# A change to a kernel

A Trainium2 kernel in raw Bass. Each change is traced through the code before it is run; then its result is given, and at the end why.

## The inputs

From the reference program:

~~~python
D_MODEL = 2048
BATCH = 1
SEQ = 1024
DEPTH = 1
D_MIX = D_MODEL
D_CONV = D_MIX // 2
CONV_GROUPS = 8
CONV_WIDTH = 31
D_SSD = D_MIX - D_CONV
SSD_HEAD_DIM = 64
SSD_HEADS = D_SSD // SSD_HEAD_DIM
SSD_GROUPS = 2
SSD_STATE = 128
SSD_CONV_WIDTH = 4
SSD_CHUNK = 128
SSD_XBC = D_SSD + 2 * SSD_GROUPS * SSD_STATE
D_IN_TOTAL = 2 * D_CONV + D_SSD + SSD_XBC + SSD_HEADS
N_EXPERTS = 32
N_EXPERT_GROUPS = 8
EXPERTS_PER_GROUP = N_EXPERTS // N_EXPERT_GROUPS
TOP_K = 2
D_EXPERT = 512
MOE_BLOCK = 128
EPS = 1e-6
kernel_name = "hymba_conformer_ssd_grouped_moe_adaln"
_drawn_inputs = setup_inputs
def setup_inputs(seed: int = 0) -> dict:
    key = jax.random.key(seed)
    ks = jax.random.split(key, 26)
    f32 = jnp.float32
    n = lambda k, s, sc: jax.random.normal(k, s, f32) * sc
    gn = SSD_GROUPS * SSD_STATE
    dt0 = jnp.exp(jax.random.uniform(ks[13], (DEPTH, SSD_HEADS), f32)
                  * (np.log(0.1) - np.log(1e-3)) + np.log(1e-3))
    return {
        "x": n(ks[0], (BATCH, SEQ, D_MODEL), 1.0),
        "c": n(ks[1], (BATCH, D_MODEL), 1.0),
        "w_mod": n(ks[2], (DEPTH, D_MODEL, 6 * D_MODEL), 0.5 * D_MODEL ** -0.5),
        "b_mod": n(ks[3], (DEPTH, 6 * D_MODEL), 0.02),
        "norm1_w": 1.0 + n(ks[4], (DEPTH, D_MODEL), 0.02),
        "w_in": n(ks[5], (DEPTH, D_MODEL, D_IN_TOTAL), D_MODEL ** -0.5),
        "conv_dw_w": n(ks[6], (DEPTH, CONV_WIDTH, D_CONV), CONV_WIDTH ** -0.5),
        "conv_dw_b": n(ks[7], (DEPTH, D_CONV), 0.02),
        "conv_ln_w": 1.0 + n(ks[8], (DEPTH, D_CONV), 0.02),
        "conv_ln_b": n(ks[9], (DEPTH, D_CONV), 0.02),
        "ssd_conv_w": n(ks[10], (DEPTH, SSD_CONV_WIDTH, SSD_XBC), SSD_CONV_WIDTH ** -0.5),
        "ssd_conv_b": n(ks[11], (DEPTH, SSD_XBC), 0.02),
        "a_log": jnp.log(jax.random.uniform(ks[12], (DEPTH, SSD_HEADS), f32, 1.0, 16.0)),
        "dt_bias": dt0 + jnp.log(-jnp.expm1(-dt0)),
        "d_skip": 1.0 + n(ks[14], (DEPTH, SSD_HEADS), 0.02),
        "ssd_norm_w": 1.0 + n(ks[15], (DEPTH, D_SSD), 0.02),
        "w_out": n(ks[16], (DEPTH, D_MIX, D_MODEL), D_MIX ** -0.5),
        "norm2_w": 1.0 + n(ks[17], (DEPTH, D_MODEL), 0.02),
        "w_router": n(ks[18], (D_MODEL, N_EXPERTS), D_MODEL ** -0.5),
        "router_bias": n(ks[19], (N_EXPERTS,), 0.01),
        "w_gate": n(ks[20], (DEPTH, N_EXPERTS, D_MODEL, D_EXPERT), D_MODEL ** -0.5),
        "w_up": n(ks[21], (DEPTH, N_EXPERTS, D_MODEL, D_EXPERT), D_MODEL ** -0.5),
        "w_down": n(ks[22], (DEPTH, N_EXPERTS, D_EXPERT, D_MODEL), D_EXPERT ** -0.5),
        "final_norm_w": 1.0 + n(ks[23], (D_MODEL,), 0.02),
    }
def setup_inputs(seed=0):
    import zlib
    import numpy as np
    out = dict(_drawn_inputs(seed))
    spreads = {}
    factors = {'norm1_w': 3.723,
     'conv_dw_b': 13.842,
     'conv_ln_w': 21.635,
     'conv_ln_b': 23.286,
     'ssd_conv_b': 10.229,
     'd_skip': 51.264,
     'ssd_norm_w': 18.681,
     'final_norm_w': 8.13,
     'norm2_w': 4.422}
    for name, (base, spread) in spreads.items():
        noise = np.random.default_rng([zlib.crc32(name.encode()), seed]).standard_normal(out[name].shape)
        drawn = base * np.exp(spread * noise) if base else spread * noise
        out[name] = __import__('jax').numpy.asarray(drawn.astype(out[name].dtype))
    for name, factor in factors.items():
        out[name] = (out[name] * factor).astype(out[name].dtype)
    return out
~~~

## The kernel

This version passes the check below. Parts that the changes do not touch are left out, as marked.

~~~python
from contextlib import ExitStack
import numpy as np
import concourse.bass as bass
from concourse import mybir
F32 = mybir.dt.float32
U32 = mybir.dt.uint32
I32 = mybir.dt.int32
F32R = mybir.dt.float32r
ALU = mybir.AluOpType
ACT = mybir.ActivationFunctionType
X = mybir.AxisListType.X
ds = bass.ds
P = 128
D = 2048
KT = D // P
SEQ = 1024
TT = SEQ // P
# ... lines 18 to 22 left out
XBC = DS + 4 * P
XT = XBC // P
# ... lines 25 to 27 left out
E = 32
G = 8
FE = 512
FT = FE // P
BLK = 64
EG = E // G
PACK, SHIFT = 4, 6
MAX_ITEMS = 2 * SEQ // BLK + E - 1
NI = MAX_ITEMS + 3
EPS = 1e-6
BIG = 1e30
V_TAP, V_CB, V_LNW, V_LNB, V_STAP, V_SB, V_SNW, V_D, NV = 0, 31, 32, 33, 34, 38, 39, 40, 41
class Order:
    def __init__(self, eng, sem, base=0):
        self.eng, self.sem, self.base, self.n = eng, sem, base, 0
# ... lines 43 to 46 left out
def hybrid_layer(nc, x, c, w_mod, b_mod, norm1_w, w_in, conv_dw_w, conv_dw_b, conv_ln_w, conv_ln_b,
# ... lines 48 to 52 left out
    def scratch(name, shape, dt=F32):
        return nc.dram_tensor(name, shape, dt, kind="Internal").ap()
    ycv_d = scratch("ycv_d", (CT, P, SEQ))
    zs_d = scratch("zs_d", (CT, P, SEQ))
    xbc_d = scratch("xbc_d", (XT, P, SEQ))
    cst_d = scratch("cst_d", (TT * H, P))
    modp_d = scratch("modp_d", (7, P, 1024))
    modr_d = scratch("modr_d", (2, D))
    modg_d = scratch("modg_d", (P, D // 2))
# ... lines 62 to 67 stand in the diff
        assert name not in sems
        sems[name] = nc.alloc_semaphore(name=name)
        return sems[name]
    def retire_semaphores():
        nc.clear_and_free_semaphores(list(sems.values()))
# ... lines 73 to 78 left out
    def bcast(v, n):
        return row_of(v).broadcast_to((P, n))
    with top:
        ps = top.enter_context(nc.psum_tensor("ps", [P, 8 * 512], F32))
        ident = sb(top, "ident", [P, P])
        ones = sb(top, "ones", [P, P])
        mean_at = nc.sbuf_base
        sb(top, "mean", [P, P])
        tri_at = nc.sbuf_base
        tri = sb(top, "tri", [P, P])
        tris = sb(top, "tris", [P, P])
        epsc = sb(top, "epsc", [P, 1])
        vecs_at = nc.sbuf_base
# ... lines 92 to 94 left out
        gw = sb(top, "gw", [P, TT, 2])
# ... lines 96 to 106 left out
        with ExitStack() as st:
# ... lines 108 to 227 left out
            def evacuate_x(eng, copy, j, done):
                for q in range(4):
                    eng.wait_ge(s_xtr, 4 * j + q + 1)
                    at = xt_bank(4 * j + q)
                    copy(hT[:, 4 * q:4 * q + 4, j * P:(j + 1) * P],
                         ps[:, at:at + 512].rearrange("p (a b) -> p a b", b=P)).then_inc(done, 1)
# ... lines 234 to 263 left out
            BANK_Y, BANK_O, BANK_X, BANK_C, BANK_T = 0, 1024, 2048, 3072, 3584
# ... lines 265 to 286 left out
            def ssd_sync(sp):
# ... lines 288 to 302 left out
                sp.wait_ge(s_xs, 16 * (XT - 1))
# ... lines 304 to 309 left out
                sp.wait_ge(s_xs, 16 * XT)
# ... lines 311 to 315 left out
                sp.wait_ge(s_cb, XT)
# ... lines 317 to 342 left out
            def pe_diag(pe, j):
# ... lines 344 to 347 left out
                for g in range(2):
                    pe.wait_ge(s_m, 2 * j + g + 1)
                    for q in range(4 * g, 4 * g + 4):
                        at = BANK_Y + q * P
# ... lines 352 to 379 left out
            def ssd_tensor(pe):
                pe.wait_ge(s_pad, XT)
# ... lines 382 to 399 left out
            def ssd_scalar(act):
# ... lines 401 to 425 left out
                def round_y(j, g):
                    act.wait_ge(s_ytr, 2 * j + g + 1)
                    act.activation(toks(0, g, j), tiles(ps[:, BANK_T:BANK_T + 512]), ACT.Copy).then_inc(s_hi, 1)
# ... lines 429 to 453 left out
            def ssd_vector(dve):
                def mask(j):
# ... lines 456 to 458 left out
                    dve.tensor_tensor(cbm[:], ps[:, BANK_C:BANK_C + 2 * P].rearrange("p (g l) -> p g l", g=2),
                                      tri[:, None, :].broadcast_to((P, 2, P)), ALU.mult).then_inc(s_cbm, 1)
                    dve.wait_ge(s_cbm, j + 1)
                    for g in range(2):
                        dve.wait_ge(s_ee, 2 * j + g + 1)
                        e = ee[:, j % 3, 8 * g:8 * g + 8, :]
                        dve.tensor_tensor(e, e, cbm[:, g:g + 1, :].broadcast_to((P, 8, P)), ALU.mult).then_inc(s_m, 1)
# ... lines 466 to 522 left out
            with nc.Block() as block:
                @block.sync
                def _(sp):
# ... lines 526 to 566 left out
                def _(pool):
                    pool.memset(vrow[:], 0.0).then_inc(s_vz, 1)
                    pool.memset(ident[:], 0.0).then_inc(s_const, 1)
                    pool.memset(ones[:], 1.0).then_inc(s_const, 1)
                    pool.memset(tri[:], 1.0).then_inc(s_const, 1)
                    pool.memset(tris[:], 1.0).then_inc(s_const, 1)
# ... lines 573 to 674 left out
                def _(pe):
# ... lines 676 to 690 left out
                    def mod_columns(part):
                        pe.wait_ge(s_mrow, part + 1)
                        for a in range(PT):
                            at = sum_bank(part) + 2 * a
                            last = pe.matmul(ps[:, at:at + 2], mrows[:, a * P:(a + 1) * P], pick[:], start=True, stop=True)
                        last.then_inc(s_mcol, 1)
                    for j in range(TT):
                        pe.wait_ge(s_xn, j + 1)
                        for q in range(4):
                            wait_xt_bank_free(pe, 4 * j + q - 6)
                            for a in range(4):
                                t = 4 * q + a
                                at = xt_bank(4 * j + q) + a * P
# ... lines 704 to 821 left out
                def _(act):
# ... lines 823 to 881 left out
                    act.activation(meanr[:], ones[:], ACT.Copy, scale=1.0 / P).then_inc(s_mr, 1)
# ... lines 883 to 905 left out
                    for i in range(1, NB):
# ... lines 907 to 938 left out
                        else:
                            act.wait_ge(s_cb, XT)
                            act.activation(xc[:, 0, xbc_tile(XT - 1), :], acc[:, 0:P], ACT.Silu).then_inc(s_x6, 1)
# ... lines 942 to 1042 left out
                def _(dve):
# ... lines 1044 to 1085 left out
                    dve.tensor_copy(vecs[:, :, 0:V_D], ps[:, 3584:3584 + XT * V_D].rearrange("p (a b) -> p a b", b=V_D)).then_inc(s_colv, 1)
# ... lines 1087 to 1152 left out
                    def cs_copies():
                        dve.wait_ge(s_cs0, 1)
                        flat = lambda a: a.rearrange("p j h -> p (j h)")
                        dve.tensor_copy(flat(dx[5]), ps[:, 3328:3456]).then_inc(s_csr, 1)
                        dve.tensor_copy(flat(dx[6]), ps[:, 3072:3200]).then_inc(s_csr, 1)
                        dve.tensor_copy(flat(dx[0]), ps[:, 3200:3328]).then_inc(s_csr, 1)
# ... lines 1159 to 1203 left out
        with ExitStack() as st:
# ... lines 1205 to 1214 left out
            assert nc.sbuf_base <= wro_at
            gslot_at = wro_at + 3 * 512 * 4
            gslot = nc.alloc_sbuf_tensor_at("gslot", [P, 2, 512], F32, offset=gslot_at)
            assert gslot_at + 2 * 512 * 4 <= 229368
            xb = nc.alloc_sbuf_tensor_at("xb", [P, TT // 2, D], F32, offset=ys_off)
            mod_in = nc.alloc_sbuf_tensor_at("mod_in", [P, 5, KT], F32, offset=mean_at)
            mod_scale = nc.alloc_sbuf_tensor_at("mod_scale", [P, 2, KT // 2], F32, offset=mean_at + 5 * KT * 4)
            mod_shift = nc.alloc_sbuf_tensor_at("mod_shift", [P, 2, KT // 2], F32, offset=mean_at + 6 * KT * 4)
            x1T = nc.alloc_sbuf_tensor_at("x1T", [P, D], F32, offset=yc_at + 12 * D)
            wr = nc.alloc_sbuf_tensor_at("wr", [P, KT, E], F32, offset=mslot_at)
            wrs = nc.alloc_sbuf_tensor_at("wrs", [P, KT, E], F32, offset=mslot_at + KT * E * 4)
            wrb = nc.alloc_sbuf_tensor_at("wrb", [P, KT, E], F32, offset=gslot_at)
            v_at = (vecs_at + 31) // 32 * 32
            sqj = nc.alloc_sbuf_tensor_at("sqj", [P, 512], mybir.dt.bfloat16, offset=v_at)
            lsb = nc.alloc_sbuf_tensor_at("lsb", [P, TT // 2, E], F32, offset=v_at + 1024)[:]
            lgt = nc.alloc_sbuf_tensor_at("lgt", [P, P], F32, offset=tri_at)
            lgl = nc.alloc_sbuf_tensor_at("lgl", [P, TT // 2, P], F32, offset=yc_at + 12 * D)
# ... lines 1232 to 1238 stand in the diff
            PIECES = 2 * HALF
            flat = lambda a: a.rearrange("p a b -> p (a b)")
            small = flat(da[:])
            ssq2, std2, rst2 = small[:, 0:TT], small[:, TT:2 * TT], small[:, 2 * TT:3 * TT]
            scol, bcol, crow = small[:, 32:32 + KT], small[:, 48:48 + KT], small[:, 64:64 + E]
            mcol = flat(dtt[:])
# ... lines 1245 to 1257 left out
            s_wor, s_wos, s_wou = sem("w_out_rounded"), sem("w_out_split"), sem("w_out_used")
# ... lines 1259 to 1271 left out
            KORD = list(range(CT, 2 * CT)) + list(range(CT))
# ... lines 1273 to 1308 left out
            def load(sp, o, m):
# ... lines 1310 to 1313 left out
                if m < 8:
                    half, t0 = k_tile(q, 0)
                    src = we_gu[kind][visit(o), half, :, t0:t0 + 4, :].rearrange("c t f -> c (t f)")
                    sp.dma_start(ring[:, s, :], src).then_inc(s_we[m], 16)
                else:
                    assert m % 2 == 0 and slot(o, m + 1) == s + 1
# ... lines 1320 to 1322 left out
            def place(name, shape, dt=F32, at=None):
                if at is None:
                    at = place_at[0]
                    place_at[0] += (int(np.prod(shape[1:])) * 4 + 31) // 32 * 32
                return nc.alloc_sbuf_tensor_at(name, shape, dt, offset=ys_off + at)
            KB = 1024
            ring = place("ring", [P, NSLOT, D], F32, 0)
# ... lines 1330 to 1339 stand in the diff
            place_at[0] = NSLOT * 8 * KB
            gix, gws, grs = place("gix", [P, NI], U32), place("gws", [P, NI]), place("grs", [P, NI])
            tix, oixc, pace = place("tix", [P, 1], U32), place("oixc", [P, 1], U32), place("pace", [P, 1])
# ... lines 1343 to 1348 stand in the diff
            pace2 = nc.alloc_sbuf_tensor_at("pace2", [P, 1], F32, offset=tri_at + 480)
            assert NI * 4 <= 384
            TEMP_END = NSLOT * 8 + 17
            g2row = place("g2row", [P, HALF_ROW], F32, TEMP_END * KB)
            xrow = place("xrow", [P, HALF_ROW], F32, (TEMP_END + 4) * KB)
            xT_at = place_at[0]
            xT = place("xT", [P, KT // 2, 2, BLK])
            orow = place("orow", [P, HALF_ROW])
            gsl, hb = place("gsl", [P, FE // 2]), place("hb", [P, FE // 2])
            hidT = place("hidT", [P, 2, 2, BLK])
            xs = place("xs", [P, HALF_ROW])
            assert place_at[0] <= TEMP_END * KB
            place_at[0] = xT_at
            def t3(name, a, b=None):
                return place(name, [P, a] if b is None else [P, a, b])
            def choice_tiles(half):
                big, group, row = [P, HT, E], [P, HT, G], [P, HT]
                names = [("sgm", big), ("sel", big), ("msk", big), ("wv", big), ("q1", group), ("q2", group), ("q3", group),
                         ("q4", group), ("gs", group), ("keep", group), ("r1", row), ("r2", row)]
                if half == 0:
                    names += [("oa", big), ("ob", big)]
# ... lines 1370 to 1393 stand in the diff
            s_its, o_p5 = sem("items_stored"), sem("p5_order")
            s_gp, s_g2 = sem("g2_partials_loaded"), sem("g2_summed")
# ... lines 1396 to 1401 stand in the diff
            s_dt = [sem(f"down_part_done{t}") for t in range(FT)]
            s_xm = sem("rows_scaled")
            s_xz, s_tix, s_oixc, s_xr2, s_xt2, s_xT = (
                sem("rows_zeroed"), sem("row_index_ready"), sem("out_index_ready"), sem("rows_loaded"),
# ... lines 1406 to 1417 left out
            BANK_ID, BANK_T = 1024, 2560
            def last_item(eng):
                return eng.value_load(nitems_d[0:1, 0:1], min_val=E - 1, max_val=MAX_ITEMS - 1)
            def item_before_last(eng):
                return eng.value_load(nitems_d[0:1, 3 + E // PACK:4 + E // PACK], min_val=E - 2, max_val=MAX_ITEMS - 2)
# ... lines 1423 to 1426 left out
            with nc.Block() as block:
# ... lines 1428 to 1436 left out
                def logits(pe, j, ts=range(KT), part=0):
                    pe.wait_ge(s_xe, group(j, ts[-1] // 4) + 1)
                    at = lcols(j, part)
# ... lines 1440 to 1443 left out
                def logit_parts(pe, j):
                    late = j >= HT
                    pe.wait_ge(s_xe, group(TT - 1, 2) + 1 if late else group(j, 3) + 1)
# ... lines 1447 to 1467 left out
                def block_end(eng, b, j):
                    if j < HT - 1:
                        eng.wait_ge(s_oa, (HT - 1) * b + j + 1)
                    else:
                        eng.wait_ge(s_wou, KT * (b + 1))
# ... lines 1473 to 1513 left out
                def _(sp):
                    for g in range(PIECES):
# ... lines 1516 to 1531 left out
                        if g == HALF + 2:
                            sp.wait_ge(s_wou, HALF)
# ... lines 1534 to 1536 left out
                    sp.wait_ge(s_wou, PIECES)
# ... lines 1538 to 1556 left out
                    sp.wait_ge(s_its, 16)
# ... lines 1558 to 1582 left out
                def _(pool):
# ... lines 1584 to 1588 left out
                    pool.wait_ge(s_wou, 3)
# ... lines 1590 to 1597 left out
                    for j in range(HT, TT):
                        pool.wait_ge(s_wou, HALF + 1 + 4 * (j - HT))
# ... lines 1600 to 1602 left out
                    for j in range(HT):
                        pool.wait_ge(s_wou, HALF + 16 + 4 * j)
                        pool.wait_ge(s_res, 12 + j + 1)
                        pool.dma_start(h2_d[j * P:(j + 1) * P, :], x1_tile(j)).then_inc(s_h2s[j], 16)
                        pool.dma_start(x1_d[j * P:(j + 1) * P, :], x1_tile(j)).then_inc(s_x1[j], 16)
                    pool.wait_ge(s_wou, HALF + 44)
                    pool.iota(i128[:], [[1, P]], base=0, channel_multiplier=0).then_inc(s_io, 1)
                    pool.iota(ip[:], [[0, 1]], base=0, channel_multiplier=1).then_inc(s_io, 1)
# ... lines 1611 to 1623 stand in the diff
                        pool.tensor_tensor(pace[:], ones[:, 0:1], ones[:, 0:1], ALU.mult)
                        pool.indirect_dma_start(out=xrow[:], out_offset=None, in_=h2_half,
                                                in_offset=bass.IndirectOffsetOnAxis(ap=tix[:], axis=0),
                                                bounds_check=x_rows, oob_is_err=False).then_inc(s_xr2, 16)
                    def scatter(i):
                        pool.wait_ge(s_or, i + 1)
                        pool.tensor_copy(oixc[:], gix[:, ds(i, 1)]).then_inc(s_oixc, 1)
                        pool.wait_ge(s_oixc, i + 1)
                        pool.tensor_tensor(pace[:], ones[:, 0:1], ones[:, 0:1], ALU.mult)
                        pool.indirect_dma_start(out=x1_half,
# ... lines 1634 to 1645 stand in the diff
                    for j in range(TT):
# ... lines 1647 to 1653 stand in the diff
                        scatter(i)
                    pool.wait_ge(s_xs, n + 2)
                    gather(n + 2, gix[:, ds(n + 2, 1)])
                    for j in range(TT):
                        pool.wait_ge(s_xf[j], 16)
# ... lines 1659 to 1664 left out
                    pool.tensor_tensor(pace2[:], ones[:, 0:1], ones[:, 0:1], ALU.mult)
                    pool.indirect_dma_start(out=prow, out_offset=None, in_=x1_d[:, :],
                                            in_offset=bass.IndirectOffsetOnAxis(ap=pix[:], axis=0),
                                            bounds_check=x_tokens, oob_is_err=False).then_inc(s_pr, 16)
# ... lines 1669 to 1671 left out
                    pool.indirect_dma_start(out=out[:, :], out_offset=bass.IndirectOffsetOnAxis(ap=pix[:], axis=0),
                                            in_=prow, in_offset=None,
                                            bounds_check=x_tokens, oob_is_err=False).then_inc(s_ps, 16)
                    pool.wait_ge(s_ps, 16)
                @block.tensor
                def _(pe):
                    for g in range(PIECES):
                        half, i, k, s = g // HALF, g % KT, KORD[g % KT], g % 3
# ... lines 1680 to 1693 left out
                        last.then_inc(s_wou, 1)
                        if g in SUMS:
# ... lines 1696 to 1701 left out
                            for q in range(2):
                                at = 2048 + 1024 * (c % 2) + 512 * q
# ... lines 1704 to 1709 left out
                        if g == HALF + 7:
                            pe.wait_ge(s_wrs, 2)
                            pe.matmul(ps[:, 3584:4096], ones[:], flat(wrb[:]), start=True, stop=True).then_inc(s_cm, 1)
# ... lines 1713 to 1723 left out
                        if g == HALF + 60:
# ... lines 1725 to 1733 left out
                    pe.wait_ge(s_of, 8 * HT)
                    for n in range(2):
                        for half in range(2):
                            c0 = HALF_ROW * half + 512 * n
                            last = pe.matmul(ps[BLK * half:BLK * half + BLK, BANK_G2 + 512 * n:BANK_G2 + 512 * n + 512],
# ... lines 1739 to 1759 stand in the diff
                    n_items = last_item(pe)
                    words = [packed_word(pe, 0)]
                    pe.wait_ge(s_ls, 2)
                    pe.wait_ge(s_g2, 2)
                    pe.wait_ge(s_xs, 1)
                    transpose_rows(pe, range(8))
                    begin = 0
                    for o in range(E):
                        if o % PACK == PACK - 2 and o + 2 < E:
                            words.append(packed_word(pe, o // PACK + 1))
# ... lines 1770 to 1780 left out
                def _(act):
# ... lines 1782 to 1797 left out
                    def std(half):
                        act.wait_ge(s_sq2, half + 1)
# ... lines 1800 to 1813 left out
                    def exp_logits(half):
                        act.wait_ge(s_ls, half + 1)
                        act.activation(rex[:, HT * half:HT * half + HT, :], lsum, ACT.Exp, scale=-1.0).then_inc(s_rex, 1)
                    for g in range(PIECES):
                        act.wait_ge(s_wo[g % 3], 16 * (g // 3) + 16)
                        if g >= 3:
                            act.wait_ge(s_wou, g - 2)
# ... lines 1821 to 1823 left out
                        if g == CT:
                            act.dma_start(biasr[:], row_of(router_bias).broadcast_to((P, E))).then_inc(s_bi, 16)
                        if 1 <= g <= CT:
                            round_y(g - 1)
                        for c in range(6):
# ... lines 1829 to 1834 left out
                            if c >= 2 and g == SUMS[c] + 4:
                                act.wait_ge(s_row, c + 1)
                                at = 2048 + 1024 * (c % 2)
                                act.activation(mslot[0:1, :], ps[0:1, at:at + 1024], ACT.Copy).then_inc(s_rc, 1)
# ... lines 1839 to 1847 left out
                        if g == HALF + 6:
# ... lines 1849 to 1859 left out
                        if g == HALF + 63:
                            act.wait_ge(s_ll, HT + 1)
                            act.activation(lgl[:].rearrange("p j m -> p (j m)"), ps[:, BANK_L:BANK_L + HT * P], ACT.Copy).then_inc(s_lc, 1)
                        if g - 3 in EARLIER_AT:
                            i2, b2 = EARLIER[EARLIER_AT.index(g - 3)]
# ... lines 1865 to 1870 stand in the diff
                            evacuate(HT + j - 1, 3)
                    evacuate(TT - 1, 3)
                    std(1)
                    exp_logits(1)
# ... lines 1875 to 1878 left out
                    act.wait_ge(s_tab, 1)
                    act.dma_start(nitems_d[:, :], nit[0:1, :]).then_inc(s_its, 16)
                    act.wait_ge(s_its, 16)
# ... lines 1882 to 1920 left out
                def _(dve):
# ... lines 1922 to 1959 left out
                    def columns():
                        dve.wait_ge(s_mct, 1)
                        at = lambda v: ps[:, 3072 + v * KT:3072 + (v + 1) * KT]
                        dve.tensor_copy(small[:, 96:112], at(2)).then_inc(s_col, 1)
                        dve.tensor_copy(small[:, 112:128], at(3)).then_inc(s_col, 1)
                        dve.wait_ge(s_col, 2)
                        dve.tensor_tensor(scol, at(0), small[:, 96:112], ALU.add).then_inc(s_col, 1)
                        dve.tensor_tensor(bcol, at(1), small[:, 112:128], ALU.add).then_inc(s_col, 1)
                        dve.wait_ge(s_col, 4)
                        dve.scalar_tensor_tensor(out=scol, in0=scol, scalar=1.0, in1=at(4), op0=ALU.add, op1=ALU.mult).then_inc(s_col, 1)
# ... lines 1970 to 1978 left out
                    def bias_logits(half):
                        n = 2 * half
                        dve.wait_ge(s_lg, (HT, 3 * HT)[half])
                        rst = rst2[:, HT * half:HT * half + HT][:, :, None].broadcast_to((P, HT, E))
                        at = lcols(HT * half)
# ... lines 1984 to 1987 left out
                        dve.wait_ge(s_lsa, half + 1)
                        if half == 0:
                            dve.tensor_tensor(lsum, lsum, crow[:, None, :].broadcast_to((P, HT, E)), ALU.add).then_inc(s_ls, 1)
# ... lines 1991 to 1996 left out
                        dve.tensor_tensor(lsum, lsum, crow[:, None, :].broadcast_to((P, HT, E)), ALU.add).then_inc(s_ls, 1)
                    def reduce_squares(half):
                        dve.wait_ge(s_sqp, 16 * half + 16)
                        dve.tensor_reduce(ssq2[:, HT * half:HT * half + HT], ssqp[:, HT * half:HT * half + HT, :], X,
                                          ALU.add).then_inc(s_sq2, 1)
                    def rstd(half):
                        dve.wait_ge(s_std2, half + 1)
                        dve.reciprocal(rst2[:, HT * half:HT * half + HT], std2[:, HT * half:HT * half + HT]).then_inc(s_rst2, 1)
                        dve.wait_ge(s_rst2, half + 1)
                    def expert_columns():
                        dve.wait_ge(s_mi, 80)
                        at = lambda v: mod_in[:, v, :].rearrange("c (h t) -> c h t", h=2)
                        dve.tensor_tensor(mod_scale[:], at(0), at(2), ALU.add).then_inc(s_mo, 1)
                        dve.tensor_tensor(mod_shift[:], at(1), at(3), ALU.add).then_inc(s_mo, 1)
                        dve.wait_ge(s_mo, 2)
                        dve.scalar_tensor_tensor(out=mod_scale[:], in0=mod_scale[:], scalar=1.0, in1=at(4),
                                                 op0=ALU.add, op1=ALU.mult).then_inc(s_mo, 1)
                    order = Order(dve, o_p5)
                    tt = lambda o, a, b, op: order(dve.tensor_tensor(o, a, b, op))
                    ts = lambda o, a, s1, s2, p0, p1=None: order(
# ... lines 2017 to 2029 stand in the diff
                        tt(q2, c4[0], c4[1], ALU.min)
                        tt(q3, c4[2], c4[3], ALU.max)
                        tt(q4, c4[2], c4[3], ALU.min)
                        tt(gs, q1, q3, ALU.max)
                        tt(q1, q1, q3, ALU.min)
# ... lines 2035 to 2040 stand in the diff
                        red(r1, keep, ALU.max)
                        tt(keep, keep, bc(r1, G), ALU.is_equal)
                    def masked(sel, msk, wv, keep, **_):
                        kb = keep[:, :, :, None].broadcast_to((P, HT, G, E // G))
                        by_group = lambda a: a.rearrange("p j (g c) -> p j g c", c=E // G)
                        ts(by_group(msk), kb, BIG, -BIG, ALU.mult, ALU.add)
                        tt(by_group(wv), by_group(sel), kb, ALU.mult)
                        tt(msk, msk, wv, ALU.add)
                    def take_best(k, msk, wv, oa, ob, r1, r2, **_):
                        o = oa if k == 1 else ob
                        red(r1, msk, ALU.max)
                        tt(wv, msk, bc(r1, E), ALU.is_equal)
                        tt(wv, wv, wE[:, None, :].broadcast_to((P, HT, E)), ALU.mult)
                        red(r2, wv, ALU.max)
                        tt(o, wv, bc(r2, E), ALU.is_equal)
                        if k == 1:
                            order(dve.scalar_tensor_tensor(out=msk, in0=o, scalar=-BIG, in1=msk, op0=ALU.mult, op1=ALU.add))
                    def weigh(half, sgm, wv, oa, ob, r1, **_):
                        w = gw[:, HT * half:HT * half + HT, :]
# ... lines 2060 to 2066 left out
                    for g in range(PIECES):
# ... lines 2068 to 2094 left out
                        if g == HALF + 4:
                            columns()
                        if g == HALF + 5:
                            reduce_squares(0)
                        if g == HALF + 6:
                            scale_router(0)
                        if g == HALF + 7:
                            rstd(0)
                            scale_router(1)
                        if g == HALF + 13:
                            logit_bias()
                        if g == HALF + 9:
# ... lines 2107 to 2168 stand in the diff
                    ROW, ITEM = range(2)
# ... lines 2170 to 2191 stand in the diff
                    dve.tensor_copy(grs[:], ps[:, BANK_T + NI:BANK_T + 2 * NI]).then_inc(s_gws, 1)
                    dve.tensor_copy(gws[:], ps[:, BANK_T:BANK_T + NI]).then_inc(s_gws, 1)
                    dve.wait_ge(s_gws, 2)
                    dve.wait_ge(s_its, 16)
                    n_items = item_before_last(dve)
                    def modulate_rows(j):
                        mods = lambda m, a: m[:, :, 4 * a:4 * a + 4].rearrange("c h t -> c t h")[:, :, :, None].broadcast_to((P, 4, 2, BLK))
# ... lines 2199 to 2240 left out
                    dve.tensor_copy(pix[0:BLK, :], tok[0:BLK, ds(n_items, 1)]).then_inc(s_pix, 1)
                    dve.tensor_copy(pix[BLK:P, :], tok[BLK:P, ds(n_items + 1, 1)]).then_inc(s_pix, 1)
# ... lines 2243 to 2276 left out
~~~

## The check

Each version is built for the chip and then run in the instruction-level simulator with its race detector on. The run must end, and the outputs must be finite and agree with the reference within bounds. A version can fail by a data race, a semaphore race, a deadlock, NaN or inf, wrong values, a read of memory that it has not written, or a refusal by the build. The simulator fills memory that was never written with NaN and refuses most reads of bytes that still belong to an earlier tile. The race detector takes semaphore waits and drains, with what follows from them, as order. Queue order serves between TensorE's matmuls and transposes, except in the row-tile case below; on another engine it does not order a compute instruction's write after an earlier compute instruction's read, whatever the distance. It also counts as data races, when nothing orders them, two engines on one PSUM bank and 32-partition quadrant, reads included; two matmuls from different row tiles of one tiling mode into one bank and quadrant; and two Pool instructions in which different Q7 cores both read or both write the same 16 partitions, the cores being counted from each operand's start partition. A wait on an engine's compute instruction covers its earlier compute instructions. Most reads of SBUF or PSUM bytes last written under another tensor's name are refused, padding included.

## Change 1, to the kernel above

~~~diff
--- before.py
+++ after.py
@@ -62,6 +62,7 @@
     x1_d = scratch("x1_d", (SEQ, D))
     h2_d = scratch("h2_d", (SEQ, D))
     nitems_d = scratch("nitems_d", (1, 4 + E // 4), I32)
+    bounds_d = scratch("bounds_d", (1, 2), I32)
     top = ExitStack()
     sems = {}
     def sem(name):
@@ -1232,7 +1233,10 @@
             fold = nc.alloc_sbuf_tensor_at("fold", [P, E], F32, offset=v_at + 1536)
             wE = nc.alloc_sbuf_tensor_at("wE", [P, E], F32, offset=v_at + 1664)
             w8 = nc.alloc_sbuf_tensor_at("w8", [P, G], F32, offset=v_at + 1792)
-            assert v_at + 1824 <= vecs_at + XT * NV * 4
+            bnd = nc.alloc_sbuf_tensor_at("bnd", [P, 2], I32, offset=v_at + 1824)
+            consts = nc.alloc_sbuf_tensor_at("consts", [P, 16], F32, offset=v_at + 1856)
+            fid, pside, pf, pw = consts[:, 0:TT], consts[:, TT:TT + 1], consts[:, TT + 1:TT + 2], consts[:, 12:12 + PACK]
+            assert v_at + 1920 <= vecs_at + XT * NV * 4
             BANK_L = 3072
             HT = TT // 2
             HALF = 4 * KT
@@ -1330,10 +1334,12 @@
             LAST_FREE = NP * (E - 1) - (NSLOT - NP)
             free_slot = [SLOT[(LAST_FREE + n) % NSLOT] for n in range(NSLOT - NP)]
             frow, prow, pjunk = ring[:, free_slot[8], :], ring[:, free_slot[9], :], ring[:, slot(E - 1, 0), :]
-            hot = place("hot", [P, 2 * TT, P], F32, 64 * KB)
+            same = place("same", [P, 2 * TT, NI], F32, 64 * KB)
+            hots = [place("hot0", [P, TT, BLK], F32, 69 * KB), place("hot1", [P, TT, BLK], F32, 93 * KB)]
             gp = place("gp", [P, D], F32, 72 * KB)
-            val = place("val", [P, 2 * TT, NI], F32, 80 * KB)
-            val2 = place("val2", [P, 2 * TT, 2, NI], F32, 85 * KB)
+            val2 = place("val2", [P, 2 * TT, 2, NI], F32, 80 * KB)
+            val = place("val", [P, 2 * TT, NI], F32, 88 * KB + 512)
+            assert 2 * TT * NI * 4 <= 4 * KB + 512
             i128 = place("i128", [P, P], I32, 94 * KB)
             ip = place("ip", [P, 1], I32, 95 * KB)
             iid = place("iid", [P, TT], I32, 95 * KB + 256)
@@ -1343,6 +1349,7 @@
             ssq3, rst3 = place("ssq3", [P, TT]), place("rst3", [P, TT])
             nit = place("nit", [P, 4 + E // 4], I32)
             tok = nc.alloc_sbuf_tensor_at("tok", [P, NI], U32, offset=tri_at)
+            f128 = nc.alloc_sbuf_tensor_at("f128", [P, P], F32, offset=tri_at)
             pix = nc.alloc_sbuf_tensor_at("pix", [P, 1], U32, offset=tri_at + 384)
             pssq = nc.alloc_sbuf_tensor_at("pssq", [P, 1], F32, offset=tri_at + 416)
             prst = nc.alloc_sbuf_tensor_at("prst", [P, 1], F32, offset=tri_at + 448)
@@ -1370,24 +1377,21 @@
                 return {n: place(f"{n}_{half}", shape)[:] for n, shape in names}
             place_at[0] = 64 * KB
             early = choice_tiles(0)
-            count = t3("count", P)
             assert place_at[0] <= 72 * KB
             place_at[0] = xT_at
             late = choice_tiles(1)
             o12 = place("o12", [P, 2, TT, E])
             late["oa"], late["ob"] = o12[:, 0, HT:TT, :], o12[:, 1, HT:TT, :]
-            ab, tp = t3("ab", TT, E), t3("tp", TT, E)
+            ab, tp = t3("ab", E, TT), t3("tp", TT, E)
+            carry, incl = t3("carry", E, TT), t3("incl", E, TT)
             wv2 = place("wv2", [P, 2, TT, E])
-            f128, fid = t3("f128", P), t3("fid", TT)
-            pf, pside = t3("pf", 1), t3("pside", 1)
-            i64, f64 = place("i64", [P, P], I32), t3("f64", P)
             cnt_i, nb_i = place("cnt_i", [P, E], I32), place("nb_i", [P, E], I32)
             nb, xinc, code, first = (t3(n, E) for n in ("nb", "xinc", "code", "first"))
             df = t3("df", 2, TT)
             ci = place("ci", [P, 2 * TT], I32)
             part_i = place("part_i", [P, 2, 2 * TT], I32)
             part = t3("part", 2, 2 * TT)
-            pw, pk4, pk = t3("pw", PACK), t3("pk4", E // 4, 4), t3("pk", E // 4)
+            pk4, pk = t3("pk4", E // 4, 4), t3("pk", E // 4)
             s_io, s_ab, s_pre, s_hot, s_ids, s_tab = (
                 sem("iotas_ready"), sem("choices_ready"), sem("prefix_done"),
                 sem("one_hots_ready"), sem("slot_ids_done"), sem("items_ready"))
@@ -1396,6 +1400,7 @@
             assert place_at[0] <= TEMP_END * KB and ys_off + (TEMP_END + 8) * KB <= 229368
             s_gb = sem("g2_bias_added")
             s_gix, s_gws = sem("row_indices_ready"), sem("row_weights_ready")
+            s_bnd, s_bds = sem("bounds_ready"), sem("bounds_stored")
             s_val, s_tbl, s_xs = sem("weight_one_hots_ready"), sem("weight_table_done"), sem("rows_normed")
             s_fr, s_xf = sem("final_w_loaded"), [sem(f"x1_reloaded{j}") for j in range(TT)]
             s_guq = [sem(f"gate_up_quarter_done{q}") for q in range(4)]
@@ -1611,13 +1616,15 @@
                     pool.iota(iid[:], [[P, TT]], base=0, channel_multiplier=1).then_inc(s_io, 1)
                     for j in range(HT, TT):
                         pool.wait_ge(s_res, 16 + 8 + j - HT + 1)
+                        pool.wait_ge(s_wou, HALF + 50 + j - HT)
                         pool.dma_start(h2_d[j * P:(j + 1) * P, 0:1536], x1_tile(j)[:, 0:1536]).then_inc(s_h2s[j], 16)
+                    for j in range(HT, TT):
+                        pool.wait_ge(s_wou, HALF + 54 + j - HT)
                         pool.dma_start(x1_d[j * P:(j + 1) * P, 0:1536], x1_tile(j)[:, 0:1536]).then_inc(s_x1[j], 16)
                     for j in range(HT, TT):
                         pool.wait_ge(s_res, 16 + 12 + j - HT + 1)
                         pool.dma_start(h2_d[j * P:(j + 1) * P, 1536:D], x1_tile(j)[:, 1536:D]).then_inc(s_h2s[j], 16)
                     pool.memset(xrow[:], 0.0).then_inc(s_xz, 1)
-                    pool.wait_ge(s_its, 16)
                     def gather(i, col):
                         pool.tensor_copy(tix[:], col).then_inc(s_tix, 1)
                         pool.wait_ge(s_tix, i + 1)
@@ -1634,12 +1641,15 @@
                                                 out_offset=bass.IndirectOffsetOnAxis(ap=oixc[:], axis=0),
                                                 in_=orow[:], in_offset=None,
                                                 bounds_check=x_rows, oob_is_err=False, compute_op=ALU.add).then_inc(s_os, 16)
-                    x_rows = pool.value_load(nitems_d[0:1, 1:2], min_val=0, max_val=2 * SEQ - 1)
+                    pool.wait_ge(s_bds, 16)
+                    x_rows = pool.value_load(bounds_d[0:1, 0:1], min_val=0, max_val=2 * SEQ - 1)
+                    x_tokens = pool.value_load(bounds_d[0:1, 1:2], min_val=0, max_val=SEQ - 1)
                     pool.wait_ge(s_xz, 1)
                     for j in range(TT):
                         pool.wait_ge(s_h2s[j], 16 if j < HT else 32)
                     pool.wait_ge(s_gix, 1)
                     gather(0, gix[:, 0:1])
+                    pool.wait_ge(s_its, 16)
                     n = item_before_last(pool)
                     pool.wait_ge(s_xs, 1)
                     gather(1, gix[:, 1:2])
@@ -1647,7 +1657,6 @@
                         pool.wait_ge(s_x1[j], 16)
                     for j in range(HT):
                         pool.wait_ge(s_x1b[j], 16)
-                    x_tokens = pool.value_load(nitems_d[0:1, 2 + E // PACK:3 + E // PACK], min_val=0, max_val=SEQ - 1)
                     with pool.Fori(0, n) as i:
                         pool.wait_ge(s_xs, i + 2)
                         gather(i + 2, gix[:, ds(i + 2, 1)])
@@ -1739,21 +1748,18 @@
                                              ones[:, 0:BLK], gp[:, c0:c0 + 512], start=True, stop=True)
                     last.then_inc(s_g2, 1)
                     pe.wait_ge(s_ab, 1)
-                    for j in range(TT):
-                        last = pe.matmul(ps[:, 512:512 + E], ones[:], ab[:, j, :], start=(j == 0), stop=(j == TT - 1))
-                    last.then_inc(s_pre, 1)
-                    rhs = ab[:].rearrange("p a b -> p (a b)")
-                    pe.matmul(ps[:, 0:TT * E], tris[:], rhs, start=True, stop=False)
-                    for j in range(1, TT):
-                        last = pe.matmul(ps[:, E * j:TT * E], ones[:], rhs[:, 0:(TT - j) * E], start=False, stop=(j == TT - 1))
-                    last.then_inc(s_pre, 1)
+                    rhs = ab[:].rearrange("p e j -> p (e j)")
+                    pe.matmul(ps[:, 512:512 + TT * E], ones[:], rhs, start=True, stop=True).then_inc(s_pre, 1)
+                    pe.matmul(ps[:, 0:TT * E], tris[:], rhs, start=True, stop=True).then_inc(s_pre, 1)
+                    one_hot = lambda a: hots[a // TT][:, a % TT, None, :].broadcast_to((P, P // BLK, BLK))
                     for a in range(2 * TT):
-                        pe.wait_ge(s_hot, a + 1)
-                        last = pe.matmul(ps[:, BANK_ID:BANK_ID + NI], hot[:, a, :], val[:, a, :], start=(a == 0), stop=(a == 2 * TT - 1))
+                        if a % TT == 0:
+                            pe.wait_ge(s_hot, a // TT + 1)
+                        last = pe.matmul(ps[:, BANK_ID:BANK_ID + NI], one_hot(a), val[:, a, :], start=(a == 0), stop=(a == 2 * TT - 1))
                     last.then_inc(s_ids, 1)
                     pe.wait_ge(s_val, 1)
                     for a in range(2 * TT):
-                        last = pe.matmul(ps[:, BANK_T:BANK_T + 2 * NI], hot[:, a, :], val2[:, a, :, :].rearrange("p v n -> p (v n)"),
+                        last = pe.matmul(ps[:, BANK_T:BANK_T + 2 * NI], one_hot(a), val2[:, a, :, :].rearrange("p v n -> p (v n)"),
                                          start=(a == 0), stop=(a == 2 * TT - 1))
                     last.then_inc(s_tbl, 1)
                     pe.wait_ge(s_its, 16)
@@ -1865,6 +1871,9 @@
                             evacuate(HT + i2, b2)
                         if g == HALF + 44:
                             exp_logits(0)
+                        if g == HALF + 48:
+                            act.wait_ge(s_bnd, 2)
+                            act.dma_start(bounds_d[:, :], bnd[0:1, :]).then_inc(s_bds, 16)
                     for j in range(HT):
                         squares(7, (j,))
                         if j > 0:
@@ -2017,13 +2026,14 @@
                         dve.tensor_scalar(o, a, s1, s2, p0, p1) if p1 is not None else dve.tensor_scalar(o, a, s1, s2, p0))
                     red = lambda o, a, op: order(dve.tensor_reduce(o, a, X, op))
                     bc = lambda a, n: a[:, :, None].broadcast_to((P, HT, n))
-                    def best_group(half, sgm, sel, q1, q2, q3, q4, gs, keep, r1, **_):
+                    def scores(half, sgm, sel, **_):
                         if half == 0:
                             dve.wait_ge(s_bi, 16)
                         dve.wait_ge(s_rex, half + 1)
                         ts(sgm, rex[:, HT * half:HT * half + HT, :], 1.0, None, ALU.add)
                         order(dve.reciprocal(sgm, sgm))
                         tt(sel, sgm, biasr[:, None, :].broadcast_to((P, HT, E)), ALU.add)
+                    def group_scores(sel, q1, q2, q3, q4, gs, **_):
                         v = sel.rearrange("p j (g c) -> p j g c", c=E // G)
                         c4 = [v[:, :, :, n] for n in range(4)]
                         tt(q1, c4[0], c4[1], ALU.max)
@@ -2035,6 +2045,7 @@
                         tt(q2, q2, q4, ALU.max)
                         tt(q1, q1, q2, ALU.max)
                         tt(gs, gs, q1, ALU.add)
+                    def best_group(gs, keep, r1, **_):
                         red(r1, gs, ALU.max)
                         tt(keep, gs, bc(r1, G), ALU.is_equal)
                         tt(keep, keep, w8[:, None, :].broadcast_to((P, HT, G)), ALU.mult)
@@ -2107,62 +2118,71 @@
                             expert_columns()
                         if g == HALF + 42:
                             bias_logits(0)
+                        if g == HALF + 44:
+                            dve.memset(bnd[:, 0:1], 2 * SEQ - 1).then_inc(s_bnd, 1)
+                            dve.memset(bnd[:, 1:2], SEQ - 1).then_inc(s_bnd, 1)
+                            for a in range(PACK):
+                                order(dve.memset(pw[:, a:a + 1], float(1 << SHIFT * a)))
                         if g == HALF + 45:
                             dve.wait_ge(s_io, 3)
-                            order(dve.tensor_copy(count[:], i128[:]))
-                            ts(wE[:], count[:, 0:E], -1.0, float(E), ALU.mult, ALU.add)
-                            ts(w8[:], count[:, 0:G], -1.0, float(G), ALU.mult, ALU.add)
+                            order(dve.tensor_copy(f128[:], i128[:]))
+                            ts(wE[:], f128[:, 0:E], -1.0, float(E), ALU.mult, ALU.add)
+                            ts(w8[:], f128[:, 0:G], -1.0, float(G), ALU.mult, ALU.add)
                         if g == HALF + 46:
-                            best_group(0, **early)
-                        if g == HALF + 48:
+                            order(dve.tensor_copy(fid, iid[:]))
+                            ts(fid, fid, -1.0, float(SEQ), ALU.mult, ALU.add)
+                            order(dve.tensor_copy(pf, ip[:]))
+                            ts(pside, pf, float(BLK) - 0.5, 2.0 * SEQ, ALU.is_gt, ALU.add)
+                        if g == HALF + 47:
+                            scores(0, **early)
+                        if g == HALF + 50:
+                            group_scores(**early)
+                        if g == HALF + 51:
+                            best_group(**early)
+                        if g == HALF + 52:
                             masked(**early)
+                        if g == HALF + 53:
                             take_best(1, **early)
-                        if g == HALF + 50:
+                        if g == HALF + 55:
                             take_best(2, **early)
-                        if g == HALF + 52:
+                        if g == HALF + 57:
                             weigh(0, **early)
                     residual(7, True)
                     residual(7, False)
                     dve.wait_ge(s_res, 8 * HT)
-                    order(dve.memset(nit[:, 1:2], 2 * SEQ - 1))
-                    order(dve.memset(nit[:, 2 + E // PACK:3 + E // PACK], SEQ - 1))
-                    for a in range(PACK):
-                        order(dve.memset(pw[:, a:a + 1], float(1 << SHIFT * a)))
-                    order(dve.tensor_copy(f128[:], i128[:]))
-                    order(dve.tensor_copy(fid[:], iid[:]))
-                    ts(fid[:], fid[:], -1.0, float(SEQ), ALU.mult, ALU.add)
-                    order(dve.tensor_copy(pf[:], ip[:]))
-                    ts(i64[:], i128[:], BLK - 1, None, ALU.bitwise_and)
-                    order(dve.tensor_copy(f64[:], i64[:]))
-                    ts(pside[:], pf[:], float(BLK) - 0.5, 2.0 * SEQ, ALU.is_gt, ALU.add)
                     order(dve.tensor_copy(o12[:, 0, 0:HT, :], early["oa"]))
                     order(dve.tensor_copy(o12[:, 1, 0:HT, :], early["ob"]))
+                    order(dve.memset(carry[:], 1.0))
+                    order(dve.memset(carry[:, :, 0:1], 0.0))
                     reduce_squares(1)
                     rstd(1)
                     bias_logits(1)
-                    best_group(1, **late)
+                    scores(1, **late)
+                    group_scores(**late)
+                    best_group(**late)
                     masked(**late)
                     take_best(1, **late)
                     take_best(2, **late)
-                    dve.tensor_tensor(ab[:], o12[:, 0, :, :], o12[:, 1, :, :], ALU.add).then_inc(s_ab, 1)
+                    by_tile = lambda a: a.rearrange("p e j -> p j e")
+                    dve.tensor_tensor(by_tile(ab[:]), o12[:, 0, :, :], o12[:, 1, :, :], ALU.add).then_inc(s_ab, 1)
                     weigh(1, **late)
                     visits = lambda a: a.rearrange("p (g c) -> p c g", c=EG)
                     runs = lambda a: a.rearrange("p (c g) -> p c g", c=EG)
+                    flat = lambda a: a[:].rearrange("p e j -> p (e j)")
                     dve.wait_ge(s_pre, 1)
-                    ts(cnt_i[:], ps[:, 512:512 + E], float(BLK - 1), float(BLK), ALU.add, ALU.max)
+                    order(dve.tensor_tensor_scan(out=flat(incl), data0=flat(carry), data1=ps[:, 512:512 + TT * E], initial=0.0,
+                                                 op0=ALU.mult, op1=ALU.add))
+                    ts(cnt_i[:], incl[:, :, TT - 1], float(BLK - 1), float(BLK), ALU.add, ALU.max)
                     ts(nb_i[:], cnt_i[:], 6, None, ALU.logical_shift_right)
                     order(dve.tensor_copy(runs(nb[:]), visits(nb_i[:])))
                     order(dve.tensor_tensor_scan(out=xinc[:], data0=ones[:, 0:E], data1=nb[:], initial=0.0,
                                                  op0=ALU.mult, op1=ALU.add))
                     tt(first[:], xinc[:], nb[:], ALU.subtract)
                     ts(visits(code[:]), runs(first[:]), float(BLK), None, ALU.mult)
-                    ts(nit[:, 0:1], xinc[:, E - 1:E], -1.0, None, ALU.add)
-                    ts(nit[:, 3 + E // PACK:4 + E // PACK], xinc[:, E - 1:E], -2.0, None, ALU.add)
-                    tt(pk4[:], xinc[:].rearrange("p (w a) -> p w a", a=PACK), pw[:, None, :].broadcast_to((P, E // PACK, PACK)), ALU.mult)
-                    red(pk[:], pk4[:], ALU.add)
-                    dve.tensor_copy(nit[:, 2:2 + E // PACK], pk[:]).then_inc(s_tab, 1)
                     dve.wait_ge(s_pre, 2)
-                    tt(tp[:], ps[:, 0:TT * E].rearrange("p (j e) -> p j e", e=E), code[:, None, :].broadcast_to((P, TT, E)), ALU.add)
+                    tt(tp[:], by_tile(ps[:, 0:TT * E].rearrange("p (e j) -> p e j", j=TT)),
+                       code[:, None, :].broadcast_to((P, TT, E)), ALU.add)
+                    tt(tp[:, 1:TT, :], tp[:, 1:TT, :], by_tile(incl[:, :, 0:TT - 1]), ALU.add)
                     tt(wv2[:], tp[:, None, :, :].broadcast_to((P, 2, TT, E)), o12[:], ALU.mult)
                     red(df[:], wv2[:], ALU.add)
                     order(dve.tensor_copy(ci[:], df[:].rearrange("p k j -> p (k j)")))
@@ -2170,22 +2190,25 @@
                     ts(part_i[:, ROW, :], ci[:], BLK - 1, None, ALU.bitwise_and)
                     ts(part_i[:, ITEM, :], ci[:], 6, None, ALU.logical_shift_right)
                     order(dve.tensor_copy(part[:], part_i[:]))
+                    along = lambda a, n: a[:, :, None].broadcast_to((P, TT, n))
                     for k in range(2):
-                        for j in range(TT):
-                            a = TT * k + j
-                            dve.tensor_scalar(hot[:, a, :], f64[:], part[:, ROW, a:a + 1], None, ALU.is_equal)
-                            dve.tensor_scalar(val[:, a, :], f128[:, 0:NI], part[:, ITEM, a:a + 1], fid[:, j:j + 1],
-                                              ALU.is_equal, ALU.mult).then_inc(s_hot, 1)
+                        at = slice(TT * k, TT * k + TT)
+                        tt(same[:, at, :], f128[:, None, 0:NI].broadcast_to((P, TT, NI)), along(part[:, ITEM, at], NI), ALU.is_equal)
+                        tt(val[:, at, :], same[:, at, :], along(fid, NI), ALU.mult)
+                        dve.tensor_tensor(hots[k][:], f128[:, None, 0:BLK].broadcast_to((P, TT, BLK)), along(part[:, ROW, at], BLK),
+                                          ALU.is_equal).then_inc(s_hot, 1)
+                    ts(nit[:, 0:1], xinc[:, E - 1:E], -1.0, None, ALU.add)
+                    ts(nit[:, 3 + E // PACK:4 + E // PACK], xinc[:, E - 1:E], -2.0, None, ALU.add)
+                    tt(pk4[:], xinc[:].rearrange("p (w a) -> p w a", a=PACK), pw[:, None, :].broadcast_to((P, E // PACK, PACK)), ALU.mult)
+                    red(pk[:], pk4[:], ALU.add)
+                    dve.tensor_copy(nit[:, 2:2 + E // PACK], pk[:]).then_inc(s_tab, 1)
                     dve.wait_ge(s_ids, 1)
                     vid = ps[:, BANK_ID:BANK_ID + NI]
-                    dve.tensor_scalar(gix[:], vid, -2.0, pside[:], ALU.mult, ALU.add).then_inc(s_gix, 1)
+                    dve.tensor_scalar(gix[:], vid, -2.0, pside, ALU.mult, ALU.add).then_inc(s_gix, 1)
                     for k in range(2):
-                        for j in range(TT):
-                            a = TT * k + j
-                            dve.tensor_scalar(val2[:, a, 0, :], f128[:, 0:NI], part[:, ITEM, a:a + 1], gw[:, j, k:k + 1],
-                                              ALU.is_equal, ALU.mult)
-                            last = dve.tensor_scalar(val2[:, a, 1, :], f128[:, 0:NI], part[:, ITEM, a:a + 1], rst2[:, j:j + 1],
-                                                     ALU.is_equal, ALU.mult)
+                        at = slice(TT * k, TT * k + TT)
+                        dve.tensor_tensor(val2[:, at, 0, :], same[:, at, :], along(gw[:, :, k], NI), ALU.mult)
+                        last = dve.tensor_tensor(val2[:, at, 1, :], same[:, at, :], along(rst2[:, 0:TT], NI), ALU.mult)
                     last.then_inc(s_val, 1)
                     dve.tensor_scalar(tok[:], vid, -1.0, float(SEQ), ALU.mult, ALU.add).then_inc(s_tok, 1)
                     dve.wait_ge(s_tbl, 1)
~~~

### Trace

1. Hunks in order.
 - `bounds_d`, a (1,2) I32 DRAM scratch.
 - `bnd`, `consts` (fid, pside, pf, pw) over the old vecs bytes.
 - `same`, `hots`, `val2`, `val` placed at 64 to 95 KB; `hot` gone.
 - `f128` at `tri_at`.
 - `count`, `i64`, `f64` and others gone; `ab` becomes [E,TT]; `carry`, `incl` added.
 - `s_bnd`, `s_bds` added.
 - Pool: extra `s_wou` waits on stores, `s_its` wait moved down, bounds loaded from `bounds_d`.
 - PE: one matmul each into `ps[512:768]` and `ps[0:256]`; one-hot operand broadcast.
 - ACT: store of `bnd` at HALF+48.
 - DVE: constants set early, choice steps spread out, a scan for the counts, batched one-hots, `nit` filled later, the two `nit` memsets removed.

2. Vecs bytes. XT = 1536/128 = 12, so vecs holds 12*41*4 = 1968 bytes. `v_at` is at most 28 above `vecs_at`, so 1920+28 = 1948 fits. `bnd` covers 1824 to 1832, `consts` 1856 to 1920, `w8` ends at 1824. Columns used are 0..7, 8, 9 and 12..15; 10 and 11 are never read. No overlap.

3. Are the scratch placements disjoint? `same`: 16*66*4 = 4224 bytes, 64 to 68.2 KB. `hots0`: 2048 bytes, 69 to 71 KB. `gp`: 72 to 80. `val2`: 8448 bytes, 80 to 88.25. `val`: 88.5 KB to 92.7 KB. `hots1`: 93 to 95 KB, over `i128` at 94 KB. `i128` is last read by the ordered copy to `f128` at HALF+45, since the `i64` read is gone. `same` and `hots0` share 64 to 72 KB with `early`, whose tiles end near 67.8 KB; their last reads precede many ordered DVE instructions, and a wait on a later one covers them. Closed.

4. `f128` at `tri_at` spans 512 bytes and overlaps `tok`, `pix`, `pssq`, `prst`, `pace2` and `lgt`. The last `f128` read is the `hots[1]` compare, which increments `s_hot` to 2; PE waits for that before `s_ids`, and DVE waits `s_ids` before writing `tok`. That write-after-read is ordered. `lgt` is written in omitted lines; the printed HALF+63 copy uses `lgl`. Whether `lgt` is written after HALF+45 cannot be seen.

5. Late temporaries. Removed names save 1664 bytes and `carry` plus `incl` add 2048, a growth of 384. The printed late list adds to about 12,400 bytes and the printed small tiles before `xT_at` to about 1,100, against 17,408. Room remains.

6. Bounds path. DVE at HALF+44: `memset(bnd[:, 0:1]...)` and `memset(bnd[:, 1:2]...)` take `s_bnd` to 2. ACT at HALF+48 waits 2 and stores both columns with +16 on `s_bds`. Pool waits `s_bds` 16, then loads both. Could this cycle? DVE at HALF+44 precedes its wait for `s_rex` at HALF+47, and ACT issues `exp_logits(0)` at HALF+44, before its new wait. Pool issues its iotas before the new `s_wou` HALF+50 wait. No cycle appears.

7. Counts. `carry` is 1 except column j=0 of each expert, so the scan `carry*state + data1` restarts per expert. `incl[:, :, 7]` is the expert total; `tp` is the in-tile strict prefix, plus `code`, plus `incl` of tile j-1. For j=0 nothing is added; for j=1 `incl[...,0]`; for j=7 `incl[...,6]`. This equals the old prefix. 256 fp32 columns sit in bank 1 and 256 in bank 0, each within the Trainium skill's (PSUM — Partial Sum Buffer) one-bank limit per matmul. PE may write bank 0 while DVE reads bank 1; different banks.

8. One-hots. For k=0, `same[:, 0:8]` and `val[:, 0:8]` are ordered before the `hots[0]` compare increments; PE waits 1 at a=0 and 2 at a=8. Columns m and m+64 of the broadcast operand equal the old `f64` compare, where i & 63 repeated. `val2` reads `same` after ordered writes, and its last instruction increments `s_val`. Values agree.

9. DVE now assigns `flat` in its own scope. An earlier `flat(...)` call inside that function would fail as unbound; no printed DVE line before it has one, and the bodies of `scale_router` and `logit_bias` are omitted.

10. `nit` is `place("nit", [P, 4 + E // 4], I32)`, hence 12 columns. Writes in the new version:
 - `nit[:, 0:1]`: column 0.
 - `nit[:, 3 + E // PACK:4 + E // PACK]`: column 11.
 - `nit[:, 2:2 + E // PACK]`: columns 2..9.
 The removed lines `memset(nit[:, 1:2], 2 * SEQ - 1)` and `memset(nit[:, 2 + E // PACK:3 + E // PACK], SEQ - 1)` wrote columns 1 and 10. Their values now live in `bnd`, but do all readers skip those columns? The value_loads do: Pool takes bounds from `bounds_d`. The store does not: `act.wait_ge(s_tab, 1)` followed by `act.dma_start(nitems_d[:, :], nit[0:1, :])` is unchanged and reads all 12 columns of partition 0. Bytes 4..7 and 40..43 have no printed writer under `nit`. They lie above `ys_off + NSLOT*8 KB`, in an area laid over earlier storage, so they hold either another tensor's bytes or fill. The check names both kinds of read as failures. That nobody consumes the copied words afterwards does not remove the DMA's own read.

11. Moved `s_its` wait: `gather(0)` needs `gix`, the h2 rows and the bound, waited through `s_gix`, `s_h2s` and `s_bds`; `item_before_last` still follows `s_its`. Sound.

12. Weighing: the `nit` store is met on every schedule, before any expert work. The `lgt` and `flat` questions rest on unseen lines. The forecast is a refused read of unwritten or foreign bytes at the store of `nit`.

Verdict before the run: it reads memory that it has not written, or goes out of bounds (chance of passing: 6 in 100).

### Result

The version was refused by the build.

~~~text
AssertionError: matmul: the stationary operand (lhsT) lowers to [[512, 128], [0, 2], [1, 64]], which must be a [K, M] pattern with exactly one free dimension (got 3 dims including the partition dim); slice or rearrange lhsT so its free dims merge (the compiler back end: "RHS AP can only have one free dimension")
  line 2297, in kernel: hybrid_layer(nc, *args)
  line 1685, in hybrid_layer: @block.tensor
  line 1758, in _: last = pe.matmul(ps[:, BANK_ID:BANK_ID + NI], one_hot(a), val[:, a, :], start=(a == 0), stop=(a == 2 * TT - 1))
~~~

## Trying a fix

The message says that lhsT lowers to [[512, 128], [0, 2], [1, 64]]: 128 partitions at a row of 512 = TT * BLK elements, a zero step repeated twice, then 64 columns. The change's `one_hot` makes it with `None` and `broadcast_to((P, P // BLK, BLK))`. A step of 0 does not merge with a step of 1, so two free dimensions remain where one is allowed. Step 8 passed that operand. The `BANK_T` matmul has the same slip. A repair needs a plain 64-column operand that still fills both halves of the output: two matmuls per `a`, as the printed `BANK_G2` pair does. Wider `hots` tiles would put `hots[0]` over `gp`. Step 10's columns 1 and 10 of `nit` need a writer too; step 9's `flat` would break a closure in left-out lines if one calls it earlier.

~~~diff
--- before.py
+++ after.py
@@ -1752,14 +1752,18 @@
                     pe.matmul(ps[:, 512:512 + TT * E], ones[:], rhs, start=True, stop=True).then_inc(s_pre, 1)
                     pe.matmul(ps[:, 0:TT * E], tris[:], rhs, start=True, stop=True).then_inc(s_pre, 1)
-                    one_hot = lambda a: hots[a // TT][:, a % TT, None, :].broadcast_to((P, P // BLK, BLK))
+                    one_hot = lambda a: hots[a // TT][:, a % TT, :]
                     for a in range(2 * TT):
                         if a % TT == 0:
                             pe.wait_ge(s_hot, a // TT + 1)
-                        last = pe.matmul(ps[:, BANK_ID:BANK_ID + NI], one_hot(a), val[:, a, :], start=(a == 0), stop=(a == 2 * TT - 1))
+                        for side in range(2):
+                            last = pe.matmul(ps[BLK * side:BLK * side + BLK, BANK_ID:BANK_ID + NI], one_hot(a), val[:, a, :],
+                                             start=(a == 0), stop=(a == 2 * TT - 1))
                     last.then_inc(s_ids, 1)
                     pe.wait_ge(s_val, 1)
                     for a in range(2 * TT):
-                        last = pe.matmul(ps[:, BANK_T:BANK_T + 2 * NI], one_hot(a), val2[:, a, :, :].rearrange("p v n -> p (v n)"),
-                                         start=(a == 0), stop=(a == 2 * TT - 1))
+                        for side in range(2):
+                            last = pe.matmul(ps[BLK * side:BLK * side + BLK, BANK_T:BANK_T + 2 * NI], one_hot(a),
+                                             val2[:, a, :, :].rearrange("p v n -> p (v n)"),
+                                             start=(a == 0), stop=(a == 2 * TT - 1))
                     last.then_inc(s_tbl, 1)
                     pe.wait_ge(s_its, 16)
@@ -2169,7 +2173,7 @@
                     visits = lambda a: a.rearrange("p (g c) -> p c g", c=EG)
                     runs = lambda a: a.rearrange("p (c g) -> p c g", c=EG)
-                    flat = lambda a: a[:].rearrange("p e j -> p (e j)")
+                    cells = lambda a: a[:].rearrange("p e j -> p (e j)")
                     dve.wait_ge(s_pre, 1)
-                    order(dve.tensor_tensor_scan(out=flat(incl), data0=flat(carry), data1=ps[:, 512:512 + TT * E], initial=0.0,
+                    order(dve.tensor_tensor_scan(out=cells(incl), data0=cells(carry), data1=ps[:, 512:512 + TT * E], initial=0.0,
                                                  op0=ALU.mult, op1=ALU.add))
                     ts(cnt_i[:], incl[:, :, TT - 1], float(BLK - 1), float(BLK), ALU.add, ALU.max)
@@ -2198,4 +2202,5 @@
                         dve.tensor_tensor(hots[k][:], f128[:, None, 0:BLK].broadcast_to((P, TT, BLK)), along(part[:, ROW, at], BLK),
                                           ALU.is_equal).then_inc(s_hot, 1)
+                    order(dve.memset(nit[:], 0))
                     ts(nit[:, 0:1], xinc[:, E - 1:E], -1.0, None, ALU.add)
                     ts(nit[:, 3 + E // PACK:4 + E // PACK], xinc[:, E - 1:E], -2.0, None, ALU.add)
~~~

Each stationary operand now has one free dimension of 64, and the outputs at partitions 0 and 64 fill separate quadrants, so their two accumulation groups in one bank stay independent. Both contract over all 128 partitions, so no row tiles differ. The ordered memset of `nit` precedes its other writes and `s_tab`. The remaining risk is in left-out lines: `lgt` under `f128`, and earlier owners of the bytes at 93 to 95 KB under `hots[1]`. Chance of passing: 70 in 100.

The patched version passed the check.

The run confirms that the two 64-column products build and give right values; the patched version was not run on a chip. The patch cures the fault and keeps the batched one-hots, at twice as many matmuls in those two groups. The `flat` rename guessed at left-out lines, and neither it nor the `nit` memset was tested alone.

## Why change 1 failed

Outside the `DoubleRow` perf modes, the builder requires the stationary operand to be [K, M] with exactly one free dimension. That rule comes from the message, and two free dimensions satisfy it only where they merge into one [step, count] pair. A merge here would need an outer step of 64. The old kernel used `hot[:, a, :]`, a plain run of 128, since its `f64` compare had already written both halves.

The trace in hindsight. Step 8 missed the fault. Its sentence "Columns m and m+64 of the broadcast operand equal the old `f64` compare" is true of the values, but the step never wrote out the pattern.

Step 10's gap is real in the printed code: two columns of `nit` lose their memsets, while the store to `nitems_d` still reads all 12. The patched version writes them with the added memset. The failing version was refused before any simulation, so this read was not run and could not be the first failure.

Step 12 forecast that read as the failure, without passing each new operand through the build's rules. Of the two questions it left open, the run of the patched version met no fault over `lgt`. It does not answer the one about `flat`, which the patch renamed.

To carry over. When a change alters the access pattern of a matmul's stationary operand (outside the `DoubleRow` perf modes), by an inserted axis and a broadcast or in any other way, write out its [step, count] pairs and check that the free ones merge into one, before checking the values.
